# A change to a kernel

A Trainium2 kernel in Tile. Each change is traced through the code before it is run; then its result is given, and at the end why.

## The inputs

From the reference program:

~~~python
D_MODEL = 1024
BATCH = 1
SEQ = 1024
DEPTH = 1
GRID_W = 64
FN_GROUPS = 4
FN_GROUP_DIM = 64
FN_WIDTH = FN_GROUPS * FN_GROUP_DIM
NA_HEADS = 8
NA_HEAD_DIM = 64
NA_WIDTH = NA_HEADS * NA_HEAD_DIM
NA_KR_MAX = 8
NA_KC = 16
NA_QC = 16
NA_KCB = 2 * NA_KC
NA_NCB = GRID_W // NA_QC
NEG_INF = -1e30
SSM_GROUPS = 16
SSM_GROUP_DIM = 16
SSM_WIDTH = SSM_GROUPS * SSM_GROUP_DIM
SSM_STATE = 64
DT_MIN = 1e-3
DT_MAX = 1e-1
N_BRANCH = 3
D_FF = 4 * D_MODEL
D_IN = FN_WIDTH + 3 * NA_WIDTH + SSM_WIDTH + N_BRANCH * D_MODEL
RMS_EPS = 1e-6
kernel_name = 'hybrid_fnet_natten_s5_encoder'
_drawn_inputs = setup_inputs
def setup_inputs(seed: int = 0) -> dict:
    key = jax.random.key(seed)
    ks = jax.random.split(key, 24)
    L = DEPTH
    def nrm(i, shape, scale):
        return scale * jax.random.normal(ks[i], shape, jnp.float32)
    n_idx = jnp.arange(SSM_STATE, dtype=jnp.float32)
    shp_a = (L, 2, SSM_GROUPS, SSM_STATE)
    return {
        'x': nrm(0, (BATCH, SEQ, D_MODEL), 1.0),
        'g_mix': 1.0 + nrm(1, (L, D_MODEL), 0.01),
        'w_in': nrm(2, (L, D_MODEL, D_IN), D_MODEL ** -0.5),
        'na_rpb': nrm(3, (L, NA_HEADS, 2 * NA_KR_MAX - 1, 2 * NA_KC - 1), 0.02),
        'ssm_a_re': -0.5 + nrm(4, shp_a, 0.01),
        'ssm_a_im': math.pi * n_idx + nrm(5, shp_a, 0.01),
        'ssm_log_dt': jax.random.uniform(ks[6], (L, 2, SSM_GROUPS), jnp.float32,
                                         math.log(DT_MIN), math.log(DT_MAX)),
        'ssm_b_re': nrm(7, (L, 2, SSM_GROUPS, SSM_STATE, SSM_GROUP_DIM), (2 * SSM_GROUP_DIM) ** -0.5),
        'ssm_b_im': nrm(8, (L, 2, SSM_GROUPS, SSM_STATE, SSM_GROUP_DIM), (2 * SSM_GROUP_DIM) ** -0.5),
        'ssm_c_re': nrm(9, (L, 2, SSM_GROUPS, SSM_GROUP_DIM, SSM_STATE), 2 ** -0.5),
        'ssm_c_im': nrm(10, (L, 2, SSM_GROUPS, SSM_GROUP_DIM, SSM_STATE), 2 ** -0.5),
        'ssm_d': nrm(11, (L, SSM_WIDTH), 1.0),
        'w_glu': nrm(12, (L, SSM_WIDTH, SSM_WIDTH), SSM_WIDTH ** -0.5),
        'w_br_fn': nrm(13, (L, FN_WIDTH, D_MODEL), FN_WIDTH ** -0.5),
        'w_br_na': nrm(14, (L, NA_WIDTH, D_MODEL), NA_WIDTH ** -0.5),
        'w_br_ssm': nrm(15, (L, SSM_WIDTH, D_MODEL), SSM_WIDTH ** -0.5),
        'w_out': nrm(16, (L, D_MODEL, D_MODEL), D_MODEL ** -0.5),
        'g_ffn': 1.0 + nrm(17, (L, D_MODEL), 0.01),
        'w_up': nrm(18, (L, D_MODEL, D_FF), D_MODEL ** -0.5),
        'w_down': nrm(19, (L, D_FF, D_MODEL), D_FF ** -0.5),
        'g_final': 1.0 + nrm(20, (D_MODEL,), 0.01),
    }
def setup_inputs(seed=0):
    import zlib
    import numpy as np
    out = dict(_drawn_inputs(seed))
    spreads = {}
    factors = {'g_mix': 8.0, 'na_rpb': 29.078, 'ssm_a_re': 64.0, 'g_ffn': 33.291, 'g_final': 35.121}
    for name, (base, spread) in spreads.items():
        noise = np.random.default_rng([zlib.crc32(name.encode()), seed]).standard_normal(out[name].shape)
        drawn = base * np.exp(spread * noise) if base else spread * noise
        out[name] = __import__('jax').numpy.asarray(drawn.astype(out[name].dtype))
    for name, factor in factors.items():
        out[name] = (out[name] * factor).astype(out[name].dtype)
    return out
~~~

## The kernel

This version passes the check below. Parts that the changes do not touch are left out, as marked.

~~~python
import math
from contextlib import ExitStack
import numpy as np
import concourse.bass as bass
import concourse.tile as tile
from concourse import mybir
from concourse._compat import with_exitstack
F32 = mybir.dt.float32
F32R = mybir.dt.float32r
I32 = mybir.dt.int32
AF = mybir.ActivationFunctionType
ALU = mybir.AluOpType
P = 128
D = 1024
N = 1024
W = 64
H2 = 512
EPS = 1e-6
TC = 8
NK = 128
# ... lines 21 to 30 left out
CS = (0, 8, 24, 32)
JT = (0, 1, 1, 2)
class Side:
    def __init__(self, gen, rate):
        self.gen = gen
        self.rate = rate
        self.credit = 0.0
        self.done = False
    def step(self):
        if not self.done:
            try:
                next(self.gen)
            except StopIteration:
                self.done = True
    def tick(self):
        self.credit += self.rate
        while self.credit >= 1.0 and not self.done:
            self.credit -= 1.0
            self.step()
    def finish(self):
        while not self.done:
            self.step()
class Trunk:
    def __init__(self, ctx, tc, aps):
        self.tc = tc
        self.nc = tc.nc
        self.a = aps
        self.sp = ctx.enter_context(tc.tile_pool(name="sp", bufs=36))
        self.wp = ctx.enter_context(tc.tile_pool(name="wp", bufs=4))
        self.mp = ctx.enter_context(tc.tile_pool(name="mp", bufs=21))
        self.cp = ctx.enter_context(tc.tile_pool(name="cp", bufs=1))
        self.tp = ctx.enter_context(tc.tile_pool(name="tp", bufs=1))
        self.pp = ctx.enter_context(tc.tile_pool(name="pp", bufs=8, space=bass.MemoryType.PSUM))
        self.n = 0
        self.sides = []
        self.wq = []
        self.wpos = 0
        self.wraw = {}
        self.wsplit = {}
        self.u_scr = self.nc.dram_tensor("u_scr", (256, 1024), F32, kind="Internal").ap()
        self.b_scr = self.nc.dram_tensor("b_scr", (8, 2, P, 1024), F32, kind="Internal").ap()
        self.y_scr = self.nc.dram_tensor("y_scr", (2, 8, 16, 8, 128), F32, kind="Internal").ap()
        self.t_scr = self.nc.dram_tensor("t_scr", (3, 8, P, 1024), F32, kind="Internal").ap()
        self.x_scr = self.nc.dram_tensor("x_scr", (8, P, 1024), F32, kind="Internal").ap()
        self.h_scr = self.nc.dram_tensor("h_scr", (16, 7, P, 512), F32, kind="Internal").ap()
        self.v_scr = self.nc.dram_tensor("v_scr", (4, W, 8, 4, P), F32, kind="Internal").ap()
# ... lines 77 to 79 left out
    def s(self, shape, dt=F32, nm="s"):
        return self.sp.tile(shape, dt, tag="s", name=self.name(nm))
    def m(self, shape, dt=F32, nm="m"):
        return self.mp.tile(shape, dt, tag="m", name=self.name(nm))
    def c(self, shape, dt=F32, nm="c"):
        nm = self.name(nm)
        return self.cp.tile(shape, dt, tag=nm, name=nm)
    def tiny(self, shape, dt=F32, nm="t", bufs=4):
        return self.tp.tile(shape, dt, tag=nm, name=self.name(nm), bufs=bufs)
    def ps(self, shape):
        return self.pp.tile(shape, F32, tag="ps", name=self.name("ps"))
    def dma(self, out, in_):
        return self.nc.sync.dma_start(out=out, in_=in_)
# ... lines 93 to 97 left out
    def side(self, gen, rate):
        s = Side(gen, rate)
        self.sides.append(s)
        return s
    def w_raw(self, i):
        if i >= len(self.wq) or i in self.wraw or i in self.wsplit:
            return
        src, shape = self.wq[i]
        t = self.wp.tile(shape, F32, tag="w", name=self.name("wr"))
        self.dma(t, src)
        self.wraw[i] = t
    def w_cut(self, i):
        if i >= len(self.wq) or i in self.wsplit:
            return
        self.w_raw(i)
        r = self.wraw.pop(i)
        shape = self.wq[i][1]
        big = shape[1] * shape[2] > 512
        hi = self.s(shape, F32R, "wh") if big else self.m(shape, F32R, "wh")
        lo = self.s(shape, F32R, "wl") if big else self.m(shape, F32R, "wl")
        self.nc.scalar.copy(hi, r)
        self.nc.vector.tensor_tensor(out=lo, in0=r, in1=hi.bitcast(F32), op=ALU.subtract)
        self.wsplit[i] = (hi, lo)
    def w_next(self, count=1, ahead=1, far=2):
        i = self.wpos
        self.wpos += count
        for j in range(i, i + count):
            self.w_cut(j)
        got = [self.wsplit.pop(j) for j in range(i, i + count)]
        self.w_ahead(ahead, far)
        return got
    def w_ahead(self, cut, raw):
        for j in range(self.wpos, self.wpos + raw):
            self.w_raw(j)
        for j in range(self.wpos, self.wpos + cut):
            self.w_cut(j)
    def mm(self, out, pairs, start=True, stop=True, more=False):
        last = len(pairs) - 1
        for i, (l, r) in enumerate(pairs):
            self.nc.tensor.matmul(out=out, lhsT=l, rhs=r, start=start and i == 0, stop=stop and i == last,
                                  skip_group_check=more)
    def mm_main(self, out, pairs, every=3):
        last = len(pairs) - 1
        for i, (l, r) in enumerate(pairs):
            self.nc.tensor.matmul(out=out, lhsT=l, rhs=r, start=i == 0, stop=i == last)
            if i % every == every - 1:
                self.tick()
    @staticmethod
    def three(lh, ll, rh, rl):
        return [(lh, rh), (lh, rl), (ll, rh)]
    def proj(self, w, act, half, blocks=False):
        wh, wl = w
        ps = self.ps([P, H2])
        pairs = []
        for k in range(8):
# ... lines 153 to 155 left out
            pairs += self.three(wh[:, k, :], wl[:, k, :], rh, rl)
        self.mm_main(ps, pairs)
        return ps
    def split(self, hi, lo, src, scale=None):
        nc = self.nc
        if scale is None:
            nc.scalar.copy(hi, src)
            nc.vector.tensor_tensor(out=lo, in0=src, in1=hi.bitcast(F32), op=ALU.subtract)
        else:
            nc.scalar.mul(hi, src, scale)
            nc.vector.scalar_tensor_tensor(out=lo, in0=src, scalar=scale, in1=hi.bitcast(F32), op0=ALU.mult, op1=ALU.subtract)
    def rstd(self, ss):
# ... lines 168 to 177 stand in the diff
        ss = self.tiny([P, 1], F32, "ss", 4)
        self.nc.scalar.activation(q, x, AF.Square, accum_out=ss)
        h = x if h is None else h
        self.nc.vector.tensor_scalar_mul(h, x, self.rstd(ss))
        return h
    def norm_b(self, hs, act, half, k, g):
        ps = self.ps([P, H2])
        for j in range(4):
            self.nc.tensor.transpose(ps[:, P * j:P * j + P], hs[j][:, k * P:(k + 1) * P], self.ident)
        hi, lo = act[half][k // 2]
        self.split(hi[:, k % 2, :], lo[:, k % 2, :], ps, g[:, k:k + 1])
    def act_tiles(self, half, nm):
        return [(self.s([P, 2, H2], F32R, nm + "h"), self.s([P, 2, H2], F32R, nm + "l")) for _ in range(4)]
    def cmul(self, o, a, b, ta, tb, ea, eb, conj_b=False):
        M, S, A = ALU.mult, (ALU.add if conj_b else ALU.subtract), (ALU.subtract if conj_b else ALU.add)
# ... lines 193 to 198 left out
    def stt(self, out, in0, scalar, in1, op0, op1, t):
        G = self.nc.gpsimd
        G.tensor_scalar(out=t, in0=in0, scalar1=scalar, scalar2=None, op0=op0)
        G.tensor_tensor(out=out, in0=t, in1=in1, op=op1)
    def exp16(self, out, x, t):
        G, V = self.nc.gpsimd, self.nc.vector
        n, r, q, z, zi, w = t
        G.tensor_scalar(out=n, in0=x, scalar1=LOG2E, scalar2=MAGIC, op0=ALU.mult, op1=ALU.add)
        G.tensor_scalar(out=n, in0=n, scalar1=MAGIC, scalar2=-126.0, op0=ALU.subtract, op1=ALU.max)
        self.stt(r, n, -LN2_HI, x, ALU.mult, ALU.add, w)
        self.stt(r, n, -LN2_LO, r, ALU.mult, ALU.add, w)
        G.tensor_scalar(out=q, in0=r, scalar1=EXP_C[8], scalar2=None, op0=ALU.mult)
        for i in range(7, 0, -1):
            self.stt(q, q, EXP_C[i], r, ALU.add, ALU.mult, w)
        G.tensor_scalar(out=z, in0=n, scalar1=127.0, scalar2=8388608.0, op0=ALU.add, op1=ALU.mult)
        V.tensor_copy(zi, z)
        self.stt(out, q, 1.0, zi.bitcast(F32), ALU.add, ALU.mult, w)
    def ssm_params(self):
        nc, V, G, a = self.nc, self.nc.vector, self.nc.gpsimd, self.a
        sv = self.m([P, 3, 16], F32, "ssv")
        self.dma(sv, a["ssm_v"])
        bb = self.m([P, 2, 16, 16], F32, "ssb")
        self.dma(bb, a["ssm_b"])
        cc = self.m([P, 2, 16, 16], F32, "ssc")
        self.dma(cc, a["ssm_c"])
# ... lines 224 to 262 left out
        nc.scalar.activation(sh, w, AF.Sin, scale=0.5)
# ... lines 264 to 277 left out
        self.cmul((qr, qi), (nr, li), (ar, ai), T(4), T(5), G, G, conj_b=True)
# ... lines 279 to 290 left out
        self.cmul((fr, fi), (lr, li), (c, s), T(4), T(5), G, G, conj_b=True)
# ... lines 292 to 304 left out
        for k, (xr, xi) in ((2, l2), (4, l4)):
            sh3 = [P, 16, k]
            br, bi = xr.unsqueeze(2).to_broadcast(sh3), xi.unsqueeze(2).to_broadcast(sh3)
# ... lines 308 to 327 left out
        V.tensor_tensor(out=ddiag, in0=dd.unsqueeze(2).to_broadcast([16, 16, 16]),
                        in1=self.eye16.unsqueeze(1).to_broadcast([16, 16, 16]), op=ALU.mult)
# ... lines 330 to 332 left out
        V = self.nc.gpsimd
        V.tensor_tensor(out=t1, in0=c, in1=c, op=ALU.mult)
        V.tensor_tensor(out=t2, in0=s, in1=s, op=ALU.mult)
        V.tensor_tensor(out=t1, in0=t1, in1=t2, op=ALU.add)
        V.tensor_scalar(out=t1, in0=t1, scalar1=-0.5, scalar2=1.5, op0=ALU.mult, op1=ALU.add)
        V.tensor_tensor(out=c, in0=c, in1=t1, op=ALU.mult)
        V.tensor_tensor(out=s, in0=s, in1=t1, op=ALU.mult)
    def ssm_turn_a(self, q):
        V, G = self.nc.vector, self.nc.gpsimd
# ... lines 342 to 344 left out
        V.tensor_tensor(out=f, in0=tn.unsqueeze(2).to_broadcast(sh), in1=self.kidx.unsqueeze(1).to_broadcast(sh), op=ALU.mult)
        V.tensor_scalar(out=n, in0=f, scalar1=MAGIC, scalar2=None, op0=ALU.add)
        V.tensor_scalar(out=n, in0=n, scalar1=MAGIC, scalar2=None, op0=ALU.subtract)
        V.tensor_tensor(out=f, in0=f, in1=n, op=ALU.subtract)
        self.ssm_f.append((f, n))
    def ssm_turn_b(self, q):
        V, A = self.nc.vector, self.nc.scalar
# ... lines 352 to 355 left out
        A.activation(n, f, AF.Sin, scale=0.5 * SIN_T)
        A.activation(n, n, AF.Square)
        V.tensor_scalar(out=E[:, 0], in0=n, scalar1=-2.0, scalar2=1.0, op0=ALU.mult, op1=ALU.add)
        self.ssm_E.append(E)
    def ssm_prep(self, q):
        nc, V, G, A = self.nc, self.nc.vector, self.nc.gpsimd, self.nc.scalar
# ... lines 362 to 392 left out
        for _ in range(6 if q == 0 else 0):
# ... lines 394 to 402 left out
        ps = self.ps([64, 4, P])
# ... lines 404 to 407 left out
        kt = self.m([16, 4, 16], F32, "kt")
# ... lines 409 to 412 left out
        V.tensor_tensor(out=kt, in0=kt, in1=self.ssm_dd[:, gs, :], op=ALU.add)
        V.tensor_tensor(out=kp[:, :, 7, :], in0=kp[:, :, 7, :], in1=kt, op=ALU.add)
# ... lines 415 to 420 left out
    def ssm_data(self, q):
        nc, V, G, A = self.nc, self.nc.vector, self.nc.gpsimd, self.nc.scalar
# ... lines 423 to 426 left out
        L = 4 * NK
        flat = lambda t: t.rearrange("p g k -> p (g k)")
        rz = self.m(sh, F32, "rz")
        V.tensor_tensor(out=rz, in0=self.ssm_keep[:, 0, 4 * q:4 * q + 4].unsqueeze(2).to_broadcast(sh),
                        in1=self.kmask.unsqueeze(1).to_broadcast(sh), op=ALU.mult)
# ... lines 432 to 439 left out
        V.tensor_tensor(out=ta, in0=pv[0], in1=E[:, 0], op=ALU.mult)
        V.tensor_tensor(out=tb, in0=pv[1], in1=E[:, 1], op=ALU.mult)
        yield
        V.tensor_tensor(out=tc_, in0=pv[1], in1=E[:, 0], op=ALU.mult)
        V.tensor_tensor(out=td, in0=pv[0], in1=E[:, 1], op=ALU.mult)
        yield
        V.tensor_tensor(out=ta, in0=ta, in1=tb, op=ALU.add)
        V.tensor_tensor(out=tc_, in0=tc_, in1=td, op=ALU.subtract)
# ... lines 448 to 458 left out
        V.tensor_tensor(out=ta, in0=zs[0], in1=E[:, 0], op=ALU.mult)
        V.tensor_tensor(out=tb, in0=zs[1], in1=E[:, 1], op=ALU.mult)
        yield
        V.tensor_tensor(out=td, in0=zs[1], in1=E[:, 0], op=ALU.mult)
        V.tensor_tensor(out=tc_, in0=zs[0], in1=E[:, 1], op=ALU.mult)
        yield
        V.tensor_tensor(out=ta, in0=ta, in1=tb, op=ALU.subtract)
        V.tensor_tensor(out=tc_, in0=tc_, in1=td, op=ALU.add)
        yield
        yield
        ps = self.ps(sh)
# ... lines 470 to 478 left out
    def ssm_gelu(self, hf):
        V, G, A = self.nc.vector, self.nc.gpsimd, self.nc.scalar
        yield
        yT = self.s([P, 8, NK], F32, "yT")
        for _ in range(3):
            yield
        self.tc.keep_in_program_order(self.dma(yT, self.y_scr[hf].rearrange("s c g k -> (c g) s k")))
        for _ in range(6):
# ... lines 487 to 491 left out
        V.scalar_tensor_tensor(out=t1, in0=t1, scalar=1.0 / 0.044715, in1=yT, op0=ALU.add, op1=ALU.mult)
        yield
        A.activation(t1, t1, AF.Tanh, scale=0.044715 * math.sqrt(2.0 / math.pi))
        yield
        V.scalar_tensor_tensor(out=g2, in0=t1, scalar=1.0, in1=yT, op0=ALU.add, op1=ALU.mult)
        self.g2[hf] = g2
        yield
    def ssm(self):
# ... lines 500 to 529 left out
        nc, V, A = self.nc, self.nc.vector, self.nc.scalar
        wh, wl = self.m([P, 2, 2, P], F32R, "glh"), self.m([P, 2, 2, P], F32R, "gll")
# ... lines 532 to 538 left out
        for _ in range(3):
            yield
        for o in range(2):
            y3 = self.s([P, NK, 8], F32, "y3")
            for half in range(2):
                ps = self.ps([P, H2])
                pairs = []
                for k in range(2):
                    sl = slice(half * H2, half * H2 + H2)
                    pairs += self.three(wh[:, o, k, :], wl[:, o, k, :], g[k][0][:, sl], g[k][1][:, sl])
                self.mm(ps, pairs)
                tg = self.m([P, 4, NK], F32, "tg")
                A.activation(tg, ps.rearrange("p (s k) -> p s k", k=NK), AF.Tanh, scale=0.5)
                yield
                s4 = slice(4 * half, 4 * half + 4)
                V.scalar_tensor_tensor(out=y3[:, :, s4].rearrange("p k s -> p s k"), in0=tg, scalar=1.0,
# ... lines 555 to 558 left out
    def spill(self, ct, y, scale=None):
        hi, lo = self.s([P, N], F32R, "sph"), self.s([P, N], F32R, "spl")
        self.split(hi, lo, y, scale)
        yield
        self.dma(self.b_scr[ct, 0], hi.bitcast(F32))
        self.dma(self.b_scr[ct, 1], lo.bitcast(F32))
        yield
    def unspill(self, ct0, kt):
        got = []
        for k in range(kt):
            row = []
            if kt == 4:
                t = [self.s([P, N], F32R, "act") for _ in range(2)]
                for i in range(2):
                    self.dma(t[i].bitcast(F32), self.b_scr[ct0 + k, i])
                row = [tuple(x[:, H2 * half:H2 * half + H2] for x in t) for half in range(2)]
            else:
                for half in range(2):
                    t = [self.m([P, H2], F32R, "act") for _ in range(2)]
                    for i in range(2):
                        self.dma(t[i].bitcast(F32), self.b_scr[ct0 + k, i, :, H2 * half:H2 * half + H2])
                    row.append(tuple(t))
            got.append(row)
        return got
    def fft(self):
        nc, V, A, G = self.nc, self.nc.vector, self.nc.scalar, self.nc.gpsimd
        ct = self.m([P, 2, 256], F32R, "ct")
        G.dma_start(out=ct, in_=self.a["dft_c"].rearrange("i p x -> p i x"))
        cols = self.tiny([P, 4, 2], F32R, "alt", 1)
        G.dma_start(out=cols, in_=self.a["dft_n"])
        Y = [self.s([P, N], F32, "yf") for _ in range(2)]
        for par in range(2):
            tab = [[self.s([P, 2, 2, 256], F32R, "pt") for _ in range(2)] for _ in range(2)]
# ... lines 592 to 598 stand in the diff
                for b in range(2):
                    ps = self.ps([P, 2, 256])
                    for i in range(2):
                        t = slice((2 * b + i) * P, (2 * b + i + 1) * P)
                        self.mm(ps[:, i, :], self.three(zh[:, t], zl[:, t], ct[:, 0, :], ct[:, 1, :]))
                    yield
                    self.split(vh[:, 2 * b:2 * b + 2, :], vl[:, 2 * b:2 * b + 2, :], ps)
                    yield
                pa, pb = self.ps([P, H2]), self.ps([P, H2])
                for ps, cs in ((pa, 0), (pb, 1)):
                    pairs = []
                    for nt in range(4):
                        c = slice(cs * P, cs * P + P)
                        th, tl = tab[0][nt // 2][:, nt % 2, cs, :], tab[1][nt // 2][:, nt % 2, cs, :]
                        pairs += self.three(vh[:, nt, c], vl[:, nt, c], th, tl)
                    self.mm(ps[:, 0:256], pairs)
                    yield
                if par == 0:
                    pairs = []
                    for nt in range(4):
                        pairs += [(vh[:, nt, 0:P], cols[:, nt, :]), (vl[:, nt, 0:P], cols[:, nt, :])]
                    self.mm(pa[:, 256:258], pairs)
                bs = self.m([P, 256], F32, "bs")
                A.copy(bs, pb[:, 0:256])
                yield
                y = Y[u]
                if par == 0:
                    V.tensor_tensor(out=y[:, 0:H2:2], in0=pa[:, 0:256], in1=bs, op=ALU.subtract)
                    V.tensor_copy(y[:, H2:H2 + 1], pa[:, 256:257])
                    V.tensor_tensor(out=y[:, H2 + 2:N:2][:, ::-1], in0=pa[:, 1:256], in1=bs[:, 1:256], op=ALU.add)
                else:
                    V.tensor_tensor(out=y[:, 1:H2:2], in0=pa[:, 0:256], in1=bs, op=ALU.subtract)
                    V.tensor_tensor(out=y[:, H2 + 1:N:2][:, ::-1], in0=pa[:, 0:256], in1=bs, op=ALU.add)
# ... lines 632 to 634 left out
        self.spilled.add("fn")
    def attn_in(self, ps, half, qk, is_q):
        nc, V, A = self.nc, self.nc.vector, self.nc.scalar
        sl = slice(half * H2, half * H2 + H2)
        for h in range(2):
            own, oth = slice(64 * h, 64 * h + 64), slice(64 - 64 * h, 128 - 64 * h)
            if is_q:
                t = qk["q", h]
                A.mul(t[own, sl], ps[own], 0.125)
                V.scalar_tensor_tensor(out=t[oth, sl], in0=ps[own], scalar=0.125, in1=t[own, sl].bitcast(F32),
                                       op0=ALU.mult, op1=ALU.subtract)
            else:
                t, lo = qk["k", h], qk["kl", h]
# ... lines 648 to 651 left out
    def attn_pair(self, pr, qk):
        nc, V, A, G = self.nc, self.nc.vector, self.nc.scalar, self.nc.gpsimd
# ... lines 654 to 670 left out
        def scores(u):
            h, j, half = units[u]
            c0 = H2 * half + P * j
            at = (slice(None), slice(4 * half, 4 * half + 12), slice(CS[j], CS[j] + 32))
# ... lines 675 to 736 left out
        for _ in range(4):
# ... lines 738 to 757 left out
    def consts(self):
        nc = self.nc
        k = self.c([P, 400], F32, "konst")
        self.dma(k, self.a["konst"])
        self.gs = self.c([P, 2, 8], F32, "gs")
        self.dma(self.gs, self.a["gs"])
# ... lines 764 to 768 left out
    def g_row(self, nm):
        t = self.s([P, D], F32, nm)
        self.nc.gpsimd.dma_start(out=t, in_=self.a[nm].partition_broadcast(P))
        return t
    def queue(self):
        a = self.a
        wi = lambda i: (a["w_in"][i], [P, 8, P])
        q = [wi(14), wi(15)]
        q += [(a["w_v"][i], [P, 2, H2]) for i in range(4)]
        for step in self.steps:
            if step[0] == "q":
# ... lines 780 to 806 stand in the diff
        def load_x():
# ... lines 808 to 813 stand in the diff
            load_x()
        self.w_raw(0)
        self.w_raw(1)
        for _ in range(4):
            load_x()
        hT = []
# ... lines 820 to 826 stand in the diff
                self.norm_b(xs[4 * half:4 * half + 4], hT, half, k, self.gs[:, 0])
                if half == 0 and k == 3:
                    self.w_cut(1)
            xs[4 * half:4 * half + 4] = [None] * 4
            if half == 0:
                ws = self.w_next(2, 0, 1)
                for t in range(4, 8):
                    self.norm_a(xs[t])
            for i in range(2):
                ps = self.proj(ws[i], hT, half)
                A.copy(uts[i][:, :, 64 * half:64 * half + 64].rearrange("p s k -> p k s"), ps.rearrange("p (k s) -> p k s", s=8))
        ssm = Side(self.ssm(), 0.4)
        del xs
        for i in range(2):
            self.dma(self.u_scr[P * i:P * i + P], uts[i].rearrange("p s k -> p (s k)"))
        del uts, ws
        wv = self.w_next(4, 1, 2)
        self.sides.append(ssm)
        for t in range(8):
            half, c0 = t // 4, (t % 4) * P
            ps = self.ps([P, H2])
            pairs = []
            for k in range(8):
                rh, rl = hT[half][k // 2]
                pairs += self.three(rh[:, k % 2, c0:c0 + P], rl[:, k % 2, c0:c0 + P], wv[k // 2][0][:, k % 2, :], wv[k // 2][1][:, k % 2, :])
            self.mm_main(ps, pairs)
            vt = self.s([P, 8, 2, 64], F32R, "vt")
            psv = ps.rearrange("p (h c) -> p h c", c=64)
            self.split(vt[:, :, 0, :], vt[:, :, 1, :], psv)
            r = 2 * (t % 2)
            self.dma(self.v_scr[r:r + 2, :, :, t // 2].rearrange("r c h x -> (r c) h x"),
# ... lines 858 to 860 left out
        def qk_in(pr):
            qk = {}
            for i in range(2):
                w = self.w_next(1, 1, 2)[0]
                for h in range(2):
                    qk["qk"[i], h] = self.s([P, N], F32R, "qk")
                    if i == 1:
                        qk["kl", h] = self.s([P, N], F32R, "qk")
                for half in range(2):
                    self.attn_in(self.proj(w, hT, half, i == 0), half, qk, i == 0)
            heads[pr] = qk
        def attention():
            for pr in range(4):
                while pr not in heads:
                    yield
                yield from self.attn_pair(pr, heads.pop(pr))
        def fn_in():
            for i in range(2):
                w = self.w_next(1, 1, 2)[0]
                ps0 = self.proj(w, hT, 0)
                ps1 = self.proj(w, hT, 1)
                t1 = self.m([P, H2], F32, "ft")
                A.copy(t1, ps1)
                zh, zl = self.s([P, 2, H2], F32R, "fh"), self.s([P, 2, H2], F32R, "fl")
                for par, op in enumerate((ALU.add, ALU.subtract)):
                    z = self.m([P, H2], F32, "fz")
                    V.tensor_tensor(out=z, in0=ps0, in1=t1, op=op)
                    self.split(zh[:, par], zl[:, par], z)
                self.zf.append([(zh[:, par], zl[:, par]) for par in range(2)])
# ... lines 890 to 926 stand in the diff
                A.activation(tg, ps, AF.Tanh, scale=0.5)
                self.dma(self.t_scr[bi, d][:, half * H2:half * H2 + H2], tg)
        tgs = []
# ... lines 930 to 936 stand in the diff
            need[bi]().finish()
            acts[bi] = self.unspill(self.order[bi][3], self.order[bi][2])
        for step in self.steps:
            if step[0] == "q":
                qk_in(int(step[1]))
                if at is None:
                    at = self.side(attention(), 0.57)
            elif step == "fn":
                fn_in()
# ... lines 946 to 965 stand in the diff
        hp = []
        fb = {j: [None] * 4 for j in range(1, 8)}
        raw = [[None] * 8, [None] * 8]
        ra = {}
        def channels(half, k):
            ps = self.ps([P, H2])
            for j in range(4):
                nc.tensor.transpose(ps[:, P * j:P * j + P], hp[4 * half + j][:, k * P:(k + 1) * P], self.ident)
            if k < 4:
                ra[half, k] = self.s([P, 2, H2], F32, "ra")
            t = ra[half, k % 4][:, k // 4]
# ... lines 977 to 979 left out
        def operand(j, kk, src):
            t = self.s([P, 2, H2], F32R, "fb")
            fb[j][kk] = t
            self.split(t[:, 0], t[:, 1], src)
        ff = FeedForward(self, fb, lambda j: more_operands(j))
        x1 = [self.s([P, D], F32, "x1") for _ in range(8)]
        for c in range(2):
            wo = self.w_next(4 + 4 * c, 8 if c == 0 else 0, 8 if c == 0 else 1)
            cs = slice(c * H2, c * H2 + H2)
            for t in range(8):
                xr = self.m([P, H2], F32, "xr")
                self.dma(xr, self.a["x"][t * P:(t + 1) * P, cs])
                ps = self.ps([P, H2])
                pairs = []
                for k in range(8):
                    mh, ml = mg[t // 2][k // 4]
                    ts_ = slice((t % 2) * P, (t % 2) * P + P)
                    wh, wl = (w[:, k % 2, :] for w in wo[k // 2]) if c == 0 else (w[:, 0, :] for w in wo[k])
                    pairs += self.three(mh[:, k % 4, ts_], ml[:, k % 4, ts_], wh, wl)
                self.mm_main(ps, pairs)
                V.tensor_tensor(out=x1[t][:, cs], in0=ps, in1=xr, op=ALU.add)
                if c == 1:
                    hp.append(self.norm_a(x1[t], self.s([P, D], F32, "h")))
                    self.dma(self.x_scr[t], x1[t])
# ... lines 1004 to 1006 left out
                    if t >= 6:
                        ff.early(2 * t - 10)
# ... lines 1009 to 1012 left out
                    if t % 2 == 1:
                        mg[t // 2] = None
        del wo, mg, mh, ml
        t1 = [None] * 4
        def more_operands(j):
            for kk in range(4):
                if j == 5:
# ... lines 1020 to 1025 left out
                    V.scalar_tensor_tensor(out=src, in0=ps, scalar=self.gs[:, 1, kk:kk + 1], in1=raw[0][kk], op0=ALU.mult, op1=ALU.subtract)
                elif j == 6:
                    ps = channels(1, kk + 4)
                    src = t1[kk] if kk % 2 else t1[kk][:, 0]
                    V.scalar_tensor_tensor(out=src, in0=ps, scalar=self.gs[:, 1, kk + 4:kk + 5], in1=src, op0=ALU.mult, op1=ALU.subtract)
                elif j == 3:
                    src = raw[1][kk + 4]
                elif j == 7:
                    src = raw[1][kk]
                    V.tensor_tensor(out=src, in0=raw[1][kk + 4], in1=src, op=ALU.subtract)
                else:
                    src = raw[0][kk + 4]
                    V.tensor_tensor(out=src, in0=src, in1=t1[kk] if kk % 2 else t1[kk][:, 0], op=ALU.subtract)
                operand(j, kk, src)
            if j == 6:
                hp[:] = []
            if j == 7:
                raw[1] = None
                for kk in range(4):
                    ra.pop((1, kk))
            if j == 4:
                raw[:] = []
                ra.clear()
                t1[:] = []
        ff.run()
class Gates:
# ... lines 1052 to 1059 stand in the diff
        return [t[:, k % 2, :] for t in self.hT[half - 1][2 * (h - 1) + k // 2]]
    def operand(self, j, k):
        if j < 4:
            return self.block(*{1: (1, 1), 2: (2, 1), 3: (2, 2)}[j], k)
        t = self.f[j][k]
        return t[:, 0], t[:, 1]
    def sums(self):
        V = self.nc.vector
        tt = lambda o, x, y, op: V.tensor_tensor(out=o, in0=x, in1=y, op=op)
        S, A = ALU.subtract, ALU.add
        raw = [self.t.m([P, H2], F32, "tr") for _ in range(4)]
        fl = lambda x: x.bitcast(F32)
        def put(j, k, src):
            if k == 0:
                self.f[j] = []
            t = self.t.s([P, 2, H2], F32R, "fg")
            self.f[j].append(t)
            self.t.split(t[:, 0], t[:, 1], src)
        for k in range(4):
            (ah, al), (bh, bl) = self.block(1, 1, k), self.block(1, 2, k)
            tt(raw[k], fl(bh), fl(ah), S)
            tt(raw[k], raw[k], fl(al), S)
            tt(raw[k], raw[k], fl(bl), A)
            put(5, k, raw[k])
            yield
            yield
        for k in range(4):
            h, l = self.block(2, 2, k)
            tt(raw[k], fl(h), raw[k], S)
            tt(raw[k], raw[k], fl(l), A)
            put(6, k, raw[k])
            yield
            yield
        for k in range(4):
            (ah, al), (bh, bl) = self.block(1, 2, k), self.block(2, 2, k)
            q = self.t.m([P, H2], F32, "tq")
            tt(q, fl(bh), fl(ah), S)
            tt(q, q, fl(al), S)
            tt(q, q, fl(bl), A)
            put(7, k, q)
            yield
            yield
        self.hT[1][0] = self.hT[1][1] = None
        for k in range(4):
            h, l = self.block(2, 1, k)
            q = self.t.m([P, H2], F32, "tq")
            tt(q, fl(h), raw[k], S)
            tt(q, q, fl(l), A)
            put(4, k, q)
            yield
            yield
# ... lines 1111 to 1129 left out
    def prep(self, c, j):
# ... lines 1131 to 1140 left out
    def product(self, c, j):
        t, V, A = self.t, self.nc.vector, self.nc.scalar
        w = self.uw.pop((c, j))
# ... lines 1144 to 1147 left out
        ps = self.ub[c, row]
        for k in range(4):
            f, ks = self.operand(j, k), slice(k * P, k * P + P)
            t.mm(ps, t.three(w[:, 0, ks], w[:, 1, ks], *f), start=first and k == 0, stop=k == 3, more=not first)
            t.tick()
        if j in (1, 5, 6):
            o = t.m([P, H2], F32, "k")
            A.copy(o, ps)
# ... lines 1156 to 1158 left out
        if j == 4:
            A.activation(x, ps, AF.Tanh, scale=0.5)
        else:
            V.tensor_tensor(out=x, in0=ps, in1=self.keep.pop((c, {2: 1, 3: 6, 7: 5}[j])), op=ALU.add)
            A.activation(x, x, AF.Tanh, scale=0.5)
        if j != 7:
            del self.ub[c, row]
        i, half = {2: (0, 0), 3: (0, 1), 7: (1, 1), 4: (1, 0)}[j]
        bi, d = t.pairs[c][i]
        self.nc.gpsimd.dma_start(out=t.t_scr[bi, d][:, half * H2:half * H2 + H2], in_=x)
    def upto(self, nm, i, ahead, what):
        at = self.done.get(nm, 0)
        for x in self.order[at:i + ahead + 1]:
            what(*x)
        self.done[nm] = max(at, min(len(self.order), i + ahead + 1))
    def begin(self):
        n, first = len(self.t.pairs), range(self.FIRST)
        self.order = [(c, j) for j in (1, 2, 5, 6, 3, 7, 4) for c in first]
        for c in range(self.FIRST, n):
            self.order.append((c, 1))
            if c > self.FIRST:
                self.order.append((c - 1, 4))
            self.order += [(c, j) for j in (2, 5, 6, 3, 7)]
# ... lines 1182 to 1187 stand in the diff
            if j == 5:
                self.load(c + 1)
            if j == 3:
                self.load(c + 2)
            self.upto("sum", i, self.AHEAD_SUMS, self.sum_of)
            self.upto("prep", i, self.AHEAD, self.prep)
            if i == n - 13:
# ... lines 1195 to 1201 stand in the diff
    AHEAD_UP = 6
    AHEAD_SUMS = 9
    AHEAD_DOWN = 5
    RAW_DOWN = 9
    FIRST = 3
    GROUP = 4
    PAIRS = 16
    def __init__(self, trunk, fb, more_operands):
        self.t = trunk
        self.nc = trunk.nc
        self.fb = fb
        self.more_operands = more_operands
        self.wu, self.ua, self.uw, self.ub = {}, {}, {}, {}
        self.hid, self.keep = {}, {}
        self.wd, self.da, self.dops, self.banks = {}, {}, {}, {}
    def split(self, nm, src):
        t = self.t.s([P, 2, H2], F32R, nm)
        self.t.split(t[:, 0], t[:, 1], src)
        return t
    def up_load(self, c):
# ... lines 1222 to 1224 left out
        for i in range(2):
            r = self.t.s([P, 8, P], F32, "wu") if c == self.FIRST - 1 else self.t.wp.tile([P, 8, P], F32, tag="w", name=self.t.name("wu"))
            self.t.dma(r, self.t.a["w_up"][2 * c + i])
            self.wu[c].append(r)
    def up_block(self, c, i, h):
        return self.wu[c][i - 1][:, 4 * h - 4:4 * h, :].rearrange("p k x -> p (k x)")
    def up_sum(self, c, j):
# ... lines 1232 to 1235 left out
        x, y, op = {5: lambda: (a(2, 1), a(2, 2), ALU.add), 6: lambda: (u[c, 5], a(1, 1), ALU.subtract),
                    3: lambda: (a(1, 2), u[c, 6], ALU.subtract), 7: lambda: (a(1, 1), a(2, 1), ALU.subtract)}[j]()
        u[c, j] = self.t.m([P, H2], F32, "us")
        self.nc.vector.tensor_tensor(out=u[c, j], in0=x, in1=y, op=op)
    def up_prep(self, c, j):
        src = self.up_block(c, 1 if j < 4 else 2, 1 if j == 1 else 2) if j in (1, 2, 4) else self.ua[c, j]
        self.uw[c, j] = self.split("uw", src)
# ... lines 1243 to 1248 left out
    def up_run(self, c, j):
        t, nc, V, A, G = self.t, self.nc, self.nc.vector, self.nc.scalar, self.nc.gpsimd
# ... lines 1251 to 1255 left out
        ps = self.ub[c, row]
        pairs = []
# ... lines 1258 to 1261 left out
        t.mm(ps, pairs, start=first, more=not first)
# ... lines 1263 to 1328 left out
        V = self.nc.vector
# ... lines 1330 to 1357 left out
    def down_run(self, g, j, p):
        last = p == self.GROUP - 1
# ... lines 1360 to 1371 left out
        at = {1: (0, 0), 2: (0, 0), 6: (0, 1), 5: (1, 1), 7: (1, 1), 3: (0, 1), 4: (1, 0)}[j]
# ... lines 1373 to 1400 left out
        tr, A, V = self.t, self.nc.scalar, self.nc.vector
        y, h, t = (tr.tiny([P, 1], F32, x, 4) for x in ("ry", "rh", "rt"))
        V.tensor_scalar(out=t, in0=self.ss[:, 0, k:k + 1], scalar1=self.ss[:, 1, k:k + 1], scalar2=D * EPS, op0=ALU.add, op1=ALU.add)
        A.activation(y, t, AF.Sqrt, scale=1.0 / D)
        V.tensor_scalar(out=h, in0=t, scalar1=-0.5 / D, scalar2=None, op0=ALU.mult)
        V.reciprocal(y, y)
        V.scalar_tensor_tensor(out=t, in0=y, scalar=h, in1=y, op0=ALU.mult, op1=ALU.mult)
        V.scalar_tensor_tensor(out=y, in0=t, scalar=1.5, in1=y, op0=ALU.add, op1=ALU.mult)
# ... lines 1409 to 1420 left out
    def upto(self, name, steps, i, ahead, what):
        at = self.done.get(name, 0)
        for s in steps[at:i + ahead + 1]:
            what(*s)
        self.done[name] = max(at, min(len(steps), i + ahead + 1))
# ... lines 1426 to 1437 left out
    def early(self, count):
        self.upto("prep", self.up, count - 1, 0, self.up_prep)
    def run(self):
# ... lines 1441 to 1443 left out
        upto = self.upto
# ... lines 1445 to 1469 left out
    def down_feed(self, down, upto, i, most_raw=99, most_ops=99):
# ... lines 1471 to 1482 left out
def _cut(x):
    f = np.asarray(x, np.float64)
    hi = f.astype(np.float32)
    b = hi.view(np.uint32).astype(np.uint64)
    b = ((b + 0x7FF + ((b >> 12) & 1)) >> 12) << 12
    hi = b.astype(np.uint32).view(np.float32)
# ... lines 1489 to 1508 left out
    for par in range(2):
# ... lines 1510 to 1521 left out
    for half in range(2):
# ... lines 1523 to 1541 left out
    for nm, kt in (("fn", 2), ("na", 4), ("ssm", 2)):
# ... lines 1543 to 1556 left out
    for half in range(2):
# ... lines 1558 to 1567 left out
def kernel(**inputs):
# ... lines 1569 to 1572 left out
    for name, a in layout(inputs).items():
        arrays[f"in_{name}"] = a
        aps[name] = nc.dram_tensor(f"in_{name}", a.shape, mybir.dt.from_np(a.dtype), kind="ExternalInput").ap()
    aps["out"] = nc.dram_tensor("out_0_dram", (N, D), F32, kind="ExternalOutput").ap()
# ... lines 1577 to 1580 left out
~~~

## The check

Each version is built for the chip and then run in the instruction-level simulator with its race detector on. The run must end, and the outputs must be finite and agree with the reference within bounds. A version can fail by a data race, a semaphore race, a deadlock, NaN or inf, wrong values, a read of memory that it has not written, or a refusal by the build. The simulator fills memory that was never written with NaN and refuses most reads of bytes that still belong to an earlier tile. Tile gives a tile its slot at its first write; tiles of one tag take their slots in the order in which the code first writes them, while other ready work may be reordered; a deadlock over slots is found when the kernel is built.

## Change 1, to the kernel above

~~~diff
--- before.py
+++ after.py
@@ -168,10 +168,10 @@
         V = self.nc.vector
         y, h, t = (self.tiny([P, 1], F32, x, 4) for x in ("ry", "rh", "rt"))
         V.tensor_scalar(out=h, in0=ss, scalar1=-0.5 / D, scalar2=-0.5 * EPS, op0=ALU.mult, op1=ALU.add)
-        V.tensor_scalar(out=y.bitcast(I32), in0=h.bitcast(I32), scalar1=-0.5, scalar2=519526879.0, op0=ALU.mult, op1=ALU.add)
-        for _ in range(3):
-            V.scalar_tensor_tensor(out=t, in0=y, scalar=h, in1=y, op0=ALU.mult, op1=ALU.mult)
-            V.scalar_tensor_tensor(out=y, in0=t, scalar=1.5, in1=y, op0=ALU.add, op1=ALU.mult)
+        self.nc.scalar.activation(y, h, AF.Sqrt, scale=-2.0)
+        V.reciprocal(y, y)
+        V.scalar_tensor_tensor(out=t, in0=y, scalar=h, in1=y, op0=ALU.mult, op1=ALU.mult)
+        V.scalar_tensor_tensor(out=y, in0=t, scalar=1.5, in1=y, op0=ALU.add, op1=ALU.mult)
         return y
     def norm_a(self, x, h=None):
         q = self.s([P, D], F32, "h") if h is None else h
@@ -592,7 +592,8 @@
             for i in range(2):
                 for b in range(2):
                     G.dma_start(out=tab[i][b], in_=self.a["dft_p"][par, i, b])
-            yield
+            for _ in range(6 if par == 0 else 1):
+                yield
             for u in range(2):
                 zh, zl = self.zf[u][par]
                 vh, vl = self.s([P, 4, 256], F32R, "vh"), self.s([P, 4, 256], F32R, "vl")
@@ -780,27 +781,22 @@
                 q += [wi(2 + int(step[1])), wi(6 + int(step[1]))]
             elif step == "fn":
                 q += [wi(0), wi(1)]
-            elif step == "L":
-                self.early.update(x for p in self.pairs for x in p)
-            elif step[0] in "tg":
+            elif step[0] == "g":
+                nm, _, kt, _ = self.order[int(step[1])]
+                q += [(a["w_br_" + nm][int(d)], [P, kt, P]) for d in step[2:]]
+            elif step[0] == "t":
                 bi, d = int(step[1]), int(step[2])
                 nm, br, kt, _ = self.order[bi]
-                if step[0] == "t" or (bi, d) not in self.early:
-                    q += [wi(16 + 8 * br + d)]
-                if step[0] == "t":
-                    self.early.add((bi, d))
-                else:
-                    q += [(a["w_br_" + nm][d], [P, kt, P])]
+                q += [wi(16 + 8 * br + d)]
         q += [(a["w_out"][0, i], [P, 2, H2]) for i in range(4)]
         q += [(a["w_out"][1, i // 2][:, i % 2:i % 2 + 1, :], [P, 1, H2]) for i in range(8)]
         self.wq = q
     def run(self):
         nc, V, A, G = self.nc, self.nc.vector, self.nc.scalar, self.nc.gpsimd
         self.order = (("ssm", 2, 2, 0), ("na", 1, 4, 2), ("fn", 0, 2, 6))
-        self.steps = ("t10 t11 q0 t12 q1 t13 t14 q2 t15 q3 t16 t17 fn t00 at t01 L g00 g01 g02 g03 g04 g05 u1 g06 g07 "
-                      "g10 g11 g12 g13 u2 g14 g20 g21 g15 g22 g23 g16 g24 g25 g17 g26 g27").split()
-        self.pairs = [((bi, d), (bi, d + 1)) for bi in (0, 2) for d in range(0, 8, 2) if (bi, d) != (0, 0)]
-        self.early = set()
+        self.steps = ("t10 t11 q0 t12 q1 t13 t14 q2 t15 q3 t16 t17 fn t00 at t01 t02 b t03 L g00 g01 g02 g03 g04 g05 u1 g06 g07 "
+                      "g10 g11 g12 g13 u2 g14 g20 g21 g15 g22 g23 g16 g24 g25 g17 g267").split()
+        self.pairs = [((bi, d), (bi, d + 1)) for bi in (0, 2) for d in range(0, 8, 2) if bi or d > 2]
         self.queue()
         self.zf, self.spilled = [], set()
         xs = []
@@ -808,6 +804,9 @@
             xs.append(self.s([P, D], F32, "x"))
             t = len(xs) - 1
             self.dma(xs[t], self.a["x"][t * P:(t + 1) * P, :])
+        one = self.tiny([P, 1], F32, "one", 1)
+        V.memset(one, 1.0)
+        A.activation(one, one, AF.Sqrt)
         load_x()
         self.consts()
         for _ in range(3):
@@ -820,7 +819,11 @@
         uts = [self.s([P, 8, NK], F32, "uT") for _ in range(2)]
         for t in range(4):
             self.norm_a(xs[t])
-        self.w_cut(0)
+        wr, shape = self.wraw.pop(0), self.wq[0][1]
+        wh, wl = (self.s(shape, F32R, n) for n in ("wh", "wl"))
+        self.tc.keep_in_program_order(A.copy(wh, wr))
+        self.tc.keep_in_program_order(V.tensor_tensor(out=wl, in0=wr, in1=wh.bitcast(F32), op=ALU.subtract))
+        self.wsplit[0] = (wh, wl)
         for half in range(2):
             hT.append(self.act_tiles(half, "hT"))
             for k in range(8):
@@ -890,37 +893,40 @@
         acc = [None] * 8
         mg = [[None] * 2 for _ in range(4)]
         acts = {}
-        def gate(bi, d):
-            nm, br, kt, ct = self.order[bi]
+        def gate(bi, ds):
             act = acts[bi]
-            wb, = self.w_next(1, 1, 2)
+            wbs = self.w_next(len(ds), 1, 2)
+            for half in range(2):
+                for d, wb in zip(ds, wbs):
+                    gated(bi, d, half, wb, act, G if len(ds) == 1 else V)
+        def gated(bi, d, half, wb, act, adds):
+            kt = self.order[bi][2]
+            sl = slice(half * H2, half * H2 + H2)
+            if bi == 0 and half == 0:
+                acc[d] = self.s([P, N], F32, "mg")
+            while len(tgs) < 5 and ahead:
+                self.dma(*ahead.pop(0)())
+            tg = tgs.pop(0)
+            pb = self.ps([P, H2])
+            pairs = []
+            for k in range(kt):
+                pairs += self.three(wb[0][:, k, :], wb[1][:, k, :], *act[k][half])
+            self.mm_main(pb, pairs)
             if bi == 0:
-                acc[d] = self.s([P, N], F32, "mg")
-            for half in range(2):
-                sl = slice(half * H2, half * H2 + H2)
-                while len(tgs) < 5 and ahead:
-                    self.dma(*ahead.pop(0)())
-                tg = tgs.pop(0)
-                pb = self.ps([P, H2])
-                pairs = []
-                for k in range(kt):
-                    pairs += self.three(wb[0][:, k, :], wb[1][:, k, :], *act[k][half])
-                self.mm_main(pb, pairs)
-                if bi == 0:
-                    V.scalar_tensor_tensor(out=acc[d][:, sl], in0=tg, scalar=1.0, in1=pb, op0=ALU.add, op1=ALU.mult)
-                    continue
-                V.scalar_tensor_tensor(out=tg, in0=tg, scalar=1.0, in1=pb, op0=ALU.add, op1=ALU.mult)
-                G.tensor_tensor(out=acc[d][:, sl], in0=acc[d][:, sl], in1=tg, op=ALU.add)
-                if bi == 2:
-                    for q in (2 * half, 2 * half + 1):
-                        if d % 4 == 0:
-                            mg[q][d // 4] = (self.s([P, 4, 256], F32R, "mh"), self.s([P, 4, 256], F32R, "ml"))
-                        hi, lo = mg[q][d // 4]
-                        self.split(hi[:, d % 4, :], lo[:, d % 4, :], acc[d][:, 256 * q:256 * q + 256], 0.5)
+                V.scalar_tensor_tensor(out=acc[d][:, sl], in0=tg, scalar=1.0, in1=pb, op0=ALU.add, op1=ALU.mult)
+                return
+            V.scalar_tensor_tensor(out=tg, in0=tg, scalar=1.0, in1=pb, op0=ALU.add, op1=ALU.mult)
+            adds.tensor_tensor(out=acc[d][:, sl], in0=acc[d][:, sl], in1=tg, op=ALU.add)
             if bi == 2:
-                acc[d] = None
+                for q in (2 * half, 2 * half + 1):
+                    if d % 4 == 0:
+                        mg[q][d // 4] = (self.s([P, 4, 256], F32R, "mh"), self.s([P, 4, 256], F32R, "ml"))
+                    hi, lo = mg[q][d // 4]
+                    self.split(hi[:, d % 4, :], lo[:, d % 4, :], acc[d][:, 256 * q:256 * q + 256], 0.5)
+                if half == 1:
+                    acc[d] = None
         def logits(bi, d):
-            wg, = self.w_next(1, *((1, 2) if bi else (1 - d, 1 - d)))
+            wg, = self.w_next(1, *((1, 2) if bi else (int(d < 3), min(2, 3 - d))))
             for half in range(2):
                 ps = self.proj(wg, hT, half)
                 tg = self.m([P, H2], F32, "tg")
@@ -930,7 +936,8 @@
         def tanh_of(bi, d, half):
             tgs.append(self.m([P, H2], F32, "tg"))
             return tgs[-1], self.t_scr[bi, d][:, half * H2:half * H2 + H2]
-        ahead = [lambda b=int(x[1]), d=int(x[2]), h=h: tanh_of(b, d, h) for x in self.steps if x[0] == "g" for h in range(2)]
+        ahead = [lambda b=int(x[1]), d=int(d), h=h: tanh_of(b, d, h)
+                 for x in self.steps if x[0] == "g" for h in range(2) for d in x[2:]]
         at, fft = None, None
         need = (lambda: ssm, lambda: at, lambda: fft)
         def fetch(bi):
@@ -946,20 +953,22 @@
             elif step == "L":
                 gates.run()
                 del gates
-                fft = self.side(self.fft(), 1.0)
+                self.sides.append(fft)
             elif step[0] == "u":
                 fetch(int(step[1]))
             elif step == "at":
                 at.finish()
-                gates = Gates(self, hT, lambda: fetch(0))
+                fft = Side(self.fft(), 1.0)
+                gates = Gates(self, hT, lambda: fetch(0), fft)
+                sums = self.side(gates.sums(), 0.5)
+            elif step == "b":
                 gates.begin()
-                sums = self.side(gates.sums(), 1.0)
             elif step[0] == "t":
                 logits(int(step[1]), int(step[2]))
             else:
-                bi, d = int(step[1]), int(step[2])
-                gate(bi, d)
-                if d == 7:
+                bi = int(step[1])
+                gate(bi, [int(d) for d in step[2:]])
+                if step[-1] == "7":
                     acts.pop(bi)
         heads = None
         del hT
@@ -1052,8 +1061,8 @@
     AHEAD = 2
     AHEAD_SUMS = 4
     FIRST = 2
-    def __init__(self, trunk, hT, last):
-        self.t, self.nc, self.hT, self.last = trunk, trunk.nc, hT, last
+    def __init__(self, trunk, hT, last, fft):
+        self.t, self.nc, self.hT, self.last, self.fft = trunk, trunk.nc, hT, last, fft
         self.f = {}
         self.wu, self.ua, self.uw, self.ub, self.keep, self.done = {}, {}, {}, {}, {}, {}
     def block(self, h, half, k):
@@ -1182,6 +1191,7 @@
         self.order.append((n - 1, 4))
         for c in first:
             self.load(c)
+        self.upto("prep", 0, 1, self.prep)
     def run(self):
         n = len(self.order)
         for i, (c, j) in enumerate(self.order):
@@ -1195,7 +1205,16 @@
                 self.last()
             if i == n - 3:
                 self.t.w_ahead(1, 2)
+            if i == n - 2:
+                self.fft.step()
             self.product(c, j)
+            if c == len(self.t.pairs) - 1 and j != 4:
+                if j in (1, 2):
+                    self.hT[0][2 * j - 2] = self.hT[0][2 * j - 1] = None
+                elif j == 3:
+                    self.hT[1][2] = self.hT[1][3] = None
+                else:
+                    self.f.pop(j)
         self.f.clear()
         self.hT[:] = []
 class FeedForward:
~~~

### Trace

1. The hunks, in order.
- `rstd`: the bit trick and three Newton rounds become ScalarE `Sqrt`, `V.reciprocal` and one round, on the tiny tiles `ry`, `rh`, `rt`.
- `fft`: yields after the table loads, 6 for `par == 0`, 1 for `par == 1`.
- `queue` and `run` head: `b`, `t02`, `t03` and `g267` are new; `pairs` starts at d = 4 for bi = 0; `early` goes.
- Tiny tile `one` [P,1]: memset, then `Sqrt`.
- `self.w_cut(0)` is written out with two ordered instructions.
- `gate` becomes `gate` plus `gated`; the add of a pair runs on VectorE; `logits` gets new look-ahead; `ahead` gets new loops.
- The step dispatch: `fft` is built at `at`, stepped in `Gates.run`, attached at `L`; `sums` runs at rate 0.5; `begin` moves to `b`.
- `Gates`: new argument, early `prep`, `fft.step()`, early release of `hT` and `f`.

2. `rstd`. h = -0.5·ss/D - 0.5·EPS is negative. `activation(y, h, AF.Sqrt, scale=-2.0)` computes sqrt(ss/D + EPS), a positive argument. After `V.reciprocal(y, y)`, t = y·h·y = -0.5·v·y², and y becomes (t + 1.5)·y, the correct Newton step. The Trainium skill, ScalarE: Activation LUTs, gives the affine as func(scale·in + bias) and measures sqrt at up to 58 ULP in [1,2); one quadratic round removes an error of that size. All operands are SBUF fp32 on legal engines.

3. `one`. `V.memset(one, 1.0)` writes all 128 partitions before `A.activation(one, one, AF.Sqrt)` reads them. The values stay finite. The tag `one` adds one tiny slot. Some of the other tiny tiles are left out, so no space sum can be formed, and the growth is small.

4. First weight. `self.w_raw(0)` precedes `self.wraw.pop(0)`, so key 0 exists. The shape is [P,8,P], 8·128 = 1024 > 512, so `w_cut` would also have used `self.s`. The copy reads `wr` and the subtraction reads `wh` after it. `w_next(2, 0, 1)` finds 0 in `wsplit`, and `w_cut(0)` returns. The two ordered instructions depend only on the DMA of `wr` and on earlier slots, so program order forms no cycle.

5. Queue against consumption. The sequence is ... wi(0), wi(1) for `fn`, then t00, t01, t02, t03, then g00 onward. `logits` look-ahead for bi = 0 is d=0: (1,2), d=1: (1,2), d=2: (1,1), d=3: (0,0). At d=2 the only raw item is t03, cut at once, so all four `wp` slots can free before `begin` loads c = 0 and 1, two `w_up`-like raws each if built as `FeedForward.up_load` is; the body of `Gates.load` is left out. Does anything raw follow during t03? The (0,0) closes that. `w_ahead(1, 2)` at i = n-3 then starts g00 and g01. `g267` appends the weights of d = 6 and 7, and `w_next(len(ds), 1, 2)` takes two.

6. Coverage of `t_scr`. bi = 1 has t10..t17. bi = 0 has t00..t03 by `logits` and pairs (4,5), (6,7) by `Gates`. bi = 2 has four pairs. That is 6 pairs and every (bi, d) is written once. Reads through `ahead` are emitted in the gates, after `gates.run()`. No row is read unwritten.

7. Order of `tgs`. `ahead` iterates x, then h, then d. `gate` iterates half, then d. For `g267` both give (6,0), (7,0), (6,1), (7,1). For single steps both give half 0, 1. The pops match. `acc[d]` is made only at half 0 of bi = 0, and cleared at half 1 of bi = 2. `mg` is made at d = 0 and d = 4, each a single step; d = 6 and 7 find it. `step[-1] == "7"` catches g07, g17 and g267; the t steps take an earlier branch.

8. Tag `m`, 21 slots, at `g267`: four `act` quadruples for kt = 2 make 8 tiles, two weights make 4, `tgs` at most 5: 17. The next cut is `w_out` [P,2,512], which goes to `s`. It fits.

9. `sums` at rate 0.5. `mm_main` over 24 pairs gives 8 ticks, so each `logits` gives 16. t01, t02 and t03 give 48 ticks, 24 steps. The first `put` of each group falls on steps 1, 9, 17 and 25. After step 24, `f[5]`, `f[6]` and `f[7]` are complete. Is `hT[1][0]` cleared while t03 still needs it? Clearing is step 25, in the first product, and `proj` builds its pairs before ticking anyway. `f[4]` needs steps 25 to 31. Products add 4 ticks, 2 steps, each, so it is complete after four products. (0,5) is at i = 4 and (0,4) at i = 12. Both are served.

10. Tag `s`, 36 slots, during t03. `hT` holds 16, `zf` 4, the t03 weight 2, `f[5..7]` 12, and the two new `uw` tiles from `self.upto("prep", 0, 1, self.prep)` 2, taking the `uw` split as an `s` tile as in `FeedForward`. That is 36, exactly full. Can a further tile close a cycle? The third `uw` at i = 0 comes after t03's matmuls, which free 2: 35. Those matmuls depend on nothing from the waiting tiles. Then four `hT` tiles, last read by t03 and by the `f[7]` group, free before four `f[4]` tiles: 35 again.

11. Could `ssm` still hold `s` slots at that time? The version before reached `hT` 16 + `zf` 4 + `f[5..7]` 12 + `uw` 3 = 35 during its first products, about 384 to 400 ticks into the run of `ssm`. The new `begin` comes at 64 + 128 + 128 + 32 + 16 + 32 = 400 ticks, and 36 is reached later still. So `ssm` is at least as far on. Its length is in left-out lines, so a small residual risk stays.

12. Early release in `Gates.run`. `block(h, half, k)` reads `hT[half-1][2*(h-1)+k//2]`. Operand 1 is (1,1): `hT[0][0..1]`. Operand 2 is (2,1): `hT[0][2..3]`. Operand 3 is (2,2): `hT[1][2..3]`. The release after j = 1 clears 0, 1; after j = 2, 2, 3; after j = 3, `hT[1][2..3]`. For the last c the tail is (5,1), (4,4), (5,2), (5,5), (5,6), (5,3), (5,7), (5,4). No later product uses a cleared operand; (4,4) and (5,4) use `f[4]`, which j != 4 spares. `sums` finished long before.

13. `fft.step()` at i = n-2, which is (5,7). It emits the loads of `ct`, `cols` and four `tab` tiles. Live `s` tiles are about `zf` 4, `f[7]` 4, `f[4]` 4 and up to 2 `uw`, so four more fit. Tag `m`: `acts[0]` 8, g00 weight 2, `ct` 1, a few `keep`, `x` and sums, under 21. `zf` was filled at `fn`. `need[2]` reads `fft` late, after it is bound, and `fetch(2)` finishes it. The additional yields shift only emission. PSUM use is unchanged by this step.

14. Weighing. Values, names, weight order and tanh order all close. The riskiest new access is the pair of early `uw` tiles that fill the 36 `s` slots in t03; it closes because t03's matmuls release `wg` without needing a later slot, and the last reads of `hT[1][0]` and `hT[1][1]` come before `f[4]`. The forecast is a pass, with the left-out `ssm` and `load` bodies as residual risk of a slot deadlock.

Verdict before the run: it passes the check (chance of passing: 82 in 100).

### Result

The version passed the check.

## Why change 1 passed

A near version deadlocked:

~~~text
DeadlockException: Deadlock detected!
Tile wr_1051_4508 (needed by I-4509, InstDMACopy from kernel.py::92) is waiting for a slot of tag 'w' of pool 'wp' (bufs=4); all of that tag's slots are held by wu_1045_4494, wu_1046_4496, wu_1047_4498, wu_1048_4500.
If the tiles on a line above must be live at the same time, raise bufs= for their tag or give some of them another tag.
  line 1595, in kernel: with tile.TileContext(nc, schedule_with_timeline_sim=True) as tc:
~~~

From that version to this one:

~~~diff
--- before.py
+++ after.py
@@ -795,5 +795,5 @@
         nc, V, A, G = self.nc, self.nc.vector, self.nc.scalar, self.nc.gpsimd
         self.order = (("ssm", 2, 2, 0), ("na", 1, 4, 2), ("fn", 0, 2, 6))
-        self.steps = ("t10 t11 q0 t12 q1 t13 t14 q2 t15 q3 t16 t17 fn t00 at t01 t02 t03 L g00 g01 g02 g03 g04 g05 u1 g06 g07 "
+        self.steps = ("t10 t11 q0 t12 q1 t13 t14 q2 t15 q3 t16 t17 fn t00 at t01 t02 b t03 L g00 g01 g02 g03 g04 g05 u1 g06 g07 "
                       "g10 g11 g12 g13 u2 g14 g20 g21 g15 g22 g23 g16 g24 g25 g17 g267").split()
         self.pairs = [((bi, d), (bi, d + 1)) for bi in (0, 2) for d in range(0, 8, 2) if bi or d > 2]
@@ -961,6 +961,7 @@
                 fft = Side(self.fft(), 1.0)
                 gates = Gates(self, hT, lambda: fetch(0), fft)
+                sums = self.side(gates.sums(), 0.5)
+            elif step == "b":
                 gates.begin()
-                sums = self.side(gates.sums(), 0.5)
             elif step[0] == "t":
                 logits(int(step[1]), int(step[2]))
~~~

The likeliest place to break was tag `w`, with `bufs=4`. `gates.begin()` loads pairs 0 and 1; the message shows four `wu` tiles filling that tag. They are still needed inside `gates.run()`, which the code issues only at `L`, after t03.

The near version called `begin` at `at`, before t01. Then `logits` for t01 called `w_next(1, 1, 2)`, whose look-ahead asks for t03's raw weight. The names agree: `wu_1045` to `wu_1048`, two names for the early `prep` tiles, then `wr_1051`. That DMA waited for the four `wu`, whose remaining readers come after t03, which itself needs the weight: a cycle (the t03 identification is likely, from name order).

Here `b` stands after t02. t01 has already asked for t03's raw weight, and t02's look-ahead `int(d < 3), min(2, 3 - d)` is (1, 1), which cuts it into `s` tiles. At d = 3 the look-ahead is (0, 0), so nothing in tag `w` is requested between `begin` and `run`. The deciding rule, from the message and the stated slot order: a tile waits while every slot of its tag is held, and first writes follow code order.

On a chip. No chip run of this version is shown, and a pass in the simulator leaves that open.

The trace in hindsight. The forecast was right. Step 5 decided it: look-ahead (1,1) at d = 2 and (0,0) at d = 3 leave no raw weight queued behind the four `wu`. One step is false: step 8 says "four `act` quadruples for kt = 2 make 8 tiles"; `unspill` makes two k times two halves, so four pairs, which is 8, and its total of 17 stands. Step 14 ranked the `s` slots riskiest, whereas the near run failed on tag `w`. The pass settles the doubts about `ssm` and `load` as to slot deadlock in this build. Steps 5, 10 and 11 leaned on left-out bodies of `Gates.load`, `Gates.prep` and `ssm`.

To carry over. When a prefetch that fills every slot of a tag is moved ahead of other work, check each later look-ahead request of that tag up to the point where the prefetched tiles are last read. Place the prefetch after the last such request whose tile is needed ahead of the prefetched tiles' remaining readers, and after its tile has a reader that can run.
